# A change to a kernel

A Trainium2 kernel in raw Bass. Each change is traced through the code before it is run; then its result is given, and at the end why.

## The inputs

From the reference program:

~~~python
D_MODEL = 2048
BATCH = 1
SEQ = 256
DEPTH = 1
CHUNK = 64
N_META = 16
HEAD_DIM = 128
SB_HEADS = 8
FOX_HEADS = 8
SB_WIDTH = SB_HEADS * HEAD_DIM
FOX_WIDTH = FOX_HEADS * HEAD_DIM
MIX_WIDTH = SB_WIDTH + FOX_WIDTH
C_IN = 3 * SB_WIDTH + 4 * FOX_WIDTH + FOX_HEADS
Q_BLOCK = 128
PEER_HEADS = 8
PEER_TOPK = 16
N_KEYS = 128
N_EXPERTS = N_KEYS * N_KEYS
D_KEY = 256
PEER_BLOCK = 128
EPS = 1e-6
N_ATTN_HEADS = 8
ATTN_WIDTH = N_ATTN_HEADS * HEAD_DIM
MOBA_BLOCK = 256
MOBA_TOPK = 3
Q_CHUNK = 32
ROPE_THETA = 10000.0
SSM_WIDTH = D_MODEL // 2
SSM_GROUP = 16
SSM_GROUPS = SSM_WIDTH // SSM_GROUP
SSM_STATE = 64
FFN_HIDDEN = 5632
CONV_WIDTH = 3
N_BRANCHES = 2
N_MOD = 6
IN_WIDTH = 3 * ATTN_WIDTH + SSM_WIDTH + N_BRANCHES * D_MODEL
NEG_INF = -1e30
_drawn_inputs = setup_inputs
def setup_inputs(seed=0):
    out = dict(first_inputs(seed))
    for name, value in second_inputs(seed + 1).items():
        if name != "x":
            out[name + "_2"] = value
    return out
def setup_inputs(seed=0):
    import zlib
    import numpy as np
    out = dict(_drawn_inputs(seed))
    spreads = {}
    factors = {'fox_q_gain': 4.75,
     'fox_k_gain': 5.353,
     'sb_out_gain': 2.991,
     'fox_out_gain': 4.491,
     'norm_ffn': 2.714,
     'b_mod_2': 7.94,
     'norm1_g_2': 8.0,
     'q_norm_g_2': 8.0,
     'k_norm_g_2': 8.0,
     'ssm_lambda_re_2': 64.0,
     'ssm_lambda_im_2': 64.0,
     'ssm_log_dt_2': 64.0,
     'ssm_b_re_2': 64.0,
     'ssm_b_im_2': 64.0,
     'ssm_c_re_2': 64.0,
     'ssm_c_im_2': 64.0,
     'w_glu_2': 3.336,
     'b_glu_2': 196.793,
     'norm2_g_2': 8.0,
     'conv_b_2': 33.473}
    for name, (base, spread) in spreads.items():
        noise = np.random.default_rng([zlib.crc32(name.encode()), seed]).standard_normal(out[name].shape)
        drawn = base * np.exp(spread * noise) if base else spread * noise
        out[name] = __import__('jax').numpy.asarray(drawn.astype(out[name].dtype))
    for name, factor in factors.items():
        out[name] = (out[name] * factor).astype(out[name].dtype)
    return out
~~~

## The kernel

This version passes the check below. Parts that the changes do not touch are left out, as marked.

~~~python
from contextlib import ExitStack, contextmanager
import numpy as np
import concourse.bass as bass
from concourse import mybir
F32 = mybir.dt.float32
F32R = mybir.dt.float32r
BF16 = mybir.dt.bfloat16
I32 = mybir.dt.int32
U32 = mybir.dt.uint32
ALU = mybir.AluOpType
ACT = mybir.ActivationFunctionType
AX = mybir.AxisListType
P = 128
SEQ = 256
META = 16
KEYS = META + SEQ
D = 2048
KC = D // P
HEADS = 8
# ... lines 20 to 30 left out
N_MOD = 6
MOD_FIRST = 3
MOD_RING = 4
# ... lines 34 to 45 left out
STREAM = [("w_in", 112), ("w_out", 32), ("w_query", 32), ("peer_u", 256), ("peer_v", 256), ("w_in_2", 128),
          ("w_glu", 8), ("w_attn_br", 16), ("w_ssm_br", 16), ("w_out_2", 32), ("w_up", 176), ("w_down", 88)]
# ... lines 48 to 53 left out
SPLITS = {"h": 4, "merged": 8, "h2": 12, "h3": 16, "ys0": 17, "ya": 18, "ys": 20, "m2": 24, "h4": 28}
# ... lines 55 to 57 left out
    def link(self, ins):
        ins.then_inc(self.sem, 1)
        self.done += 1
        self.eng.wait_ge(self.sem, self.turn + self.done)
# ... lines 62 to 75 left out
def build(nc, d, out):
    ctx = ExitStack()
    with ctx:
# ... lines 79 to 82 left out
        at = -(-nc.sbuf_base // 32) * 32
        arena = sb("arena", [P, 2 * KC * KEYS])
        hhi = nc.alloc_sbuf_tensor_at("hhi", [P, KC, KEYS], F32R, offset=at)
        hlo = nc.alloc_sbuf_tensor_at("hlo", [P, KC, KEYS], F32R, offset=at + KC * KEYS * 4)
        def split_view(name, offset, rows, row, wide):
# ... lines 88 to 105 stand in the diff
        at_big = -(-nc.sbuf_base // 32) * 32
        big = sb("big", [P, 128 * SEQ])
        ident = sb("ident", [P, P])
        ones = sb("ones", [P, P])
# ... lines 110 to 120 left out
        mod = sb("mod", [P, N_MOD * KC])
# ... lines 122 to 124 left out
        ev_first = [nc.alloc_sbuf_tensor_at("ev_first" + part, [P, SEQ], F32R, offset=at_rstd + k * KEYS * 4)
                    for k, part in enumerate(("_hi", "_lo"))]
# ... lines 127 to 137 left out
        PS = ctx.enter_context(nc.psum_tensor("PS", [P, 8, 512], F32))
# ... lines 139 to 155 left out
        xT = region(X1, KC, KEYS)
        x2 = region(128 * SEQ - KC * SEQ, KC, SEQ)
# ... lines 158 to 169 left out
        neg_wide = [region(18944 + KEYS * k, KEYS) for k in range(2)]
        seen = late[:, 0:416]
        modacc = region(19968, MOD_EARLY, D)
        modring = region(24320, MOD_RING, D)
# ... lines 174 to 181 stand in the diff
        TAIL = 88
        qx = region(TAIL * SEQ, 16, SEQ)
        sx = region((TAIL + 16) * SEQ, 2, 16, N_SUB)
        T0 = (TAIL + 32) * SEQ
# ... lines 186 to 207 left out
        s5_cos = [region(B2 + 5120 + 2048 * k, 4, SEQ) for k in range(2)]
        turned = [bst.rearrange("p a b c -> p (a b c)").rearrange("p (a b) -> p a b", a=2), region(B2, 2, SEQ)]
        a2_vn = [region(B2 + 1024 + 2560 * k, 2, SEQ) for k in range(2)]
        a2_p = [region(B2 + 1536 + 2560 * k, 2, 2, SEQ) for k in range(2)]
        a2_pt = [region(B2 + 2560 + 2560 * k, 2, 2, SEQ) for k in range(2)]
# ... lines 213 to 220 stand in the diff
        acc_t = region(0, 2, D)
        act = region(0, FC, SEQ)
        early = split_view("early", at_big + 4 * (24 * SEQ + 20), 2 * KC, 320, 320).rearrange("p (h c) w -> p h c w", h=2)
        cva = region(B2, SEQ)
# ... lines 225 to 229 left out
        quarters_used = sem("quarters_used")
# ... lines 231 to 233 left out
        banks_free = sem("banks_free")
# ... lines 235 to 273 left out
        row_ready, best_ready, best_exp, picks_done = (sem("pk_" + n) for n in "row best exp done".split())
# ... lines 275 to 294 left out
        def _(sp):
# ... lines 296 to 299 left out
            for name, halves in STREAM:
                with sp.Fori(0, halves // RING) as g:
# ... lines 302 to 304 left out
            for q in range(4):
                sp.wait_ge(y_ready, q + 1)
                sp.dma_start(out[:, 4 * q:4 * q + 4, :], x2[:, 4 * q:4 * q + 4, :]).then_inc(y_out, 16)
# ... lines 308 to 425 left out
        def _(pe):
            CUT = 240
            def three(out, hi, lo, rhi, rlo, start, stop, cut=False, **more):
                pe.matmul(out, hi, rhi, start=start, stop=False, **more)
                if cut:
                    pe.matmul(out[:, 0:CUT], hi, rlo[:, 0:CUT], start=False, stop=False, **more)
                    pe.matmul(out[:, CUT:], hi, rlo[:, CUT:], start=False, stop=False, **more)
# ... lines 433 to 438 stand in the diff
                    dense_turn(name, chunk0, width, first, inputs=inputs)
                    first += 1
                with pe.Fori(first, n) as g:
                    dense_turn(name, chunk0, width, g, cuts=cuts)
# ... lines 443 to 447 left out
            def head_sums(of, width, bank):
                for i in range(4):
                    for q in range(4):
                        o = width - of[4 * i + q].shape[-1]
                        last = pe.matmul(PS[32 * q:32 * q + 32, bank, o:width], onecol[:, 31 - i:63 - i], of[4 * i + q],
                                         start=i == 0, stop=i == 3)
                last.then_inc(head_sum, 1)
            def spread_of(n):
                row = 32 * (n % 4) + n // 4
                return ident[:, row:row + 1].to_broadcast([P, P])
            def head_spread(n, bank, of):
                pe.wait_ge(head_rstd, 1)
                pe.matmul(PS[:, bank, 0:of.shape[-1]], spread_of(n), of,
                          start=True, stop=True).then_inc(head_wide, 1)
            def dense_turn(name, chunk0, width, g, after=None, inputs=None, halves=None, shift=0, tiles=None, cuts=()):
                h0_ = FIRST[name]
                if True:
                    for c in range(4):
                        pe.wait_ge(banks_free, g * 4 + (chunk0 + c + 1))
                        for half in range(2):
                            for kc in range(8):
                                if kc % 4 == 0:
                                    pe.wait_ge(lo_ready, g * 16 + 2 * (RING + h0_ + 2 * c + half) + kc // 4 + 1)
                                    if inputs is not None and c == 0:
                                        pe.wait_ge(in_ready, inputs + 2 * half + kc // 4 + 1)
# ... lines 473 to 478 stand in the diff
                                if kc % 4 == 3:
                                    last.then_inc(quarters_used, 1)
                        if after is not None:
                            after(c)
            def dense_step(name, chunk0, c, inputs=None, width=SEQ, cut=False):
                h0_ = FIRST[name]
                hi, lo = (t[:, :, KEYS - width:] for t in (hhi, hlo)) if name == "w_in" else (in_hi_, in_lo_)
                pe.wait_ge(banks_free, 4 + chunk0 + c - 1)
                for half in range(2):
                    for kc in range(8):
# ... lines 489 to 492 left out
                        at_ = slice(kc * P, (kc + 1) * P)
                        last = three(PS[:, c % 2, 0:width], whi[:, half, at_], wlo[:, half, at_],
                                     hi[:, half * 8 + kc, :], lo[:, half * 8 + kc, :],
                                     half == 0 and kc == 0, half == 1 and kc == 7, cut and half == 0 and kc == 3)
                        if kc % 4 == 3:
                            last.then_inc(quarters_used, 1)
            def dense_half(name, chunk0, hi, lo, cuts=()):
                h0_ = FIRST[name]
                with pe.Fori(0, dict(STREAM)[name] // 8) as g:
                    for c in range(8):
                        pe.wait_ge(banks_free, g * 8 + (chunk0 + c + 1))
                        for kc in range(8):
                            if kc % 4 == 0:
                                pe.wait_ge(lo_ready, g * 16 + 2 * (RING + h0_ + c) + kc // 4 + 1)
                            at_ = slice(kc * P, (kc + 1) * P)
                            last = three(PS[:, (c + 2) % 4, 0:SEQ], whi[:, c % 2, at_], wlo[:, c % 2, at_],
                                         hi[:, kc, :], lo[:, kc, :], kc == 0, kc == 7, c in cuts and kc == 3)
                            if kc % 4 == 3:
                                last.then_inc(quarters_used, 1)
            def spread(name, turns, staged):
                h0_ = FIRST[name]
                def body(g, opening, cut):
                    for b in range(4):
                        pe.wait_ge(stage_lo, g * 4 + (staged + b + 1))
                        for half in range(2):
                            if opening and b == 0 and half == 1:
                                pe.wait_ge(banks_free, 4 + 336 + 2 * FC)
                            for m in range(8):
# ... lines 521 to 523 left out
                                at_ = slice(m * P, (m + 1) * P)
                                last = three(PS[:, (mm // 2 + 4) % 8, (mm % 2) * SEQ:(mm % 2 + 1) * SEQ], whi[:, half, at_],
                                             wlo[:, half, at_], dn_hi[:, b % 2, :], dn_lo[:, b % 2, :],
                                             opening and b == 0 and mm % 2 == 0, False, cut and b == 1 and mm == 5,
                                             skip_group_check=True)
                                if m % 4 == 3:
                                    last.then_inc(quarters_used, 1)
# ... lines 531 to 535 left out
            def spread_tokens(name, turns, staged, cuts):
                h0_ = FIRST[name]
                def body(g, opening, cut=False):
                    for b in range(4):
                        opens = opening and b == 0
                        e_hi, e_lo = ev_first if opens else (ev_hi[:, b % 2, :], ev_lo[:, b % 2, :])
                        pe.wait_ge(stage_lo, g * 4 + (staged + b + 1))
                        for half in range(2):
                            if opens:
                                pe.wait_ge(banks_free, 4 + 88 + N_SUB - 2 + 2 * half)
                            for q in range(2):
                                pe.wait_ge(lo_ready, g * 16 + 2 * (RING + h0_ + 2 * b + half) + q + 1)
                                for t in range(2):
                                    o_ = slice(t * P, (t + 1) * P)
                                    for side in range(2):
                                        bank = PS[:, t * 4 + half * 2 + q, side * SEQ:(side + 1) * SEQ]
                                        at_ = slice((2 * q + side) * SEQ, (2 * q + side + 1) * SEQ)
                                        pe.matmul(bank, e_hi[:, o_], whi[:, half, at_], start=opens and side == 0,
                                                  stop=False, skip_group_check=True)
                                        if cut and b == 1 and half == 0 and q == 1 and t == 0 and side == 0:
                                            for part in (slice(0, CUT), slice(CUT, SEQ)):
                                                pe.matmul(bank[:, part], e_hi[:, o_],
                                                          wlo[:, half, (2 * q + side) * SEQ + part.start:(2 * q + side) * SEQ + part.stop],
                                                          start=False, stop=False, skip_group_check=True)
                                        else:
                                            pe.matmul(bank, e_hi[:, o_], wlo[:, half, at_], start=False, stop=False,
                                                      skip_group_check=True)
                                        last = pe.matmul(bank, e_lo[:, o_], whi[:, half, at_], start=False,
                                                         stop=False, skip_group_check=True)
                                last.then_inc(quarters_used, 1)
                body(0, True)
                for at, until in zip((0,) + cuts, cuts + (turns,)):
# ... lines 568 to 571 left out
            def mod_sum_rows(acc, count, bank):
                for i in range(count // 4):
                    for q in range(4):
                        n = count // 4 * q + i
                        last = pe.matmul(PS[32 * q:32 * q + 32, bank, 0:P], onecol[:, 31 - i:63 - i], acc[:, n * P:(n + 1) * P],
                                         start=i == 0, stop=i == count // 4 - 1)
                last.then_inc(mod_rowed, 1)
            def mod_turn(turn, bank):
                pe.wait_ge(mod_kept, turn)
                pe.transpose(PS[:, bank, P:2 * P], mod_rows, ident[:, :]).then_inc(mod_summed, 1)
            def keep_warm(n, bank):
                for _ in range(n):
                    pe.matmul(PS[:, bank, 0:P], ones[:, :], ones[:, :], start=True, stop=True)
# ... lines 585 to 607 left out
            def fox_weights_turned(h):
# ... lines 609 to 611 left out
                for k, at_ in enumerate((META, second + META, second + META + P)):
                    pe.transpose(PS[:, 2, k * P:(k + 1) * P], fox_P[:, at_:at_ + P], ident[:, :])
                for t, at_ in enumerate((0, second)):
                    last = pe.transpose(PS[0:META, 3, t * P:(t + 1) * P], fox_P[:, at_:at_ + META], ident[:, :])
# ... lines 616 to 628 left out
            def sb_scores(h):
                pe.wait_ge(banks_free, 4 + 24 + 3 * h + 2)
                pe.wait_ge(sb_logw, h)
                for j, (a, b, q) in enumerate(Z):
                    last = pe.matmul(PS[:, 5, a:b], sb_k[:, h % 2, j * P:(j + 1) * P], sb_q[:, h % 2, q:SEQ], start=True, stop=True)
                last.then_inc(sb_z, 1)
            def sb_later(h):
                pe.wait_ge(sb_log, h + 1)
                for j, (a, b, q) in enumerate(Z):
# ... lines 638 to 648 left out
            def sb_values(h):
# ... lines 650 to 652 left out
                for j, (a, b, q) in enumerate(Z):
# ... lines 654 to 709 left out
                dense_step("w_in", 0, c, 0 if c == 0 else None, SEQ if narrow(c) else KEYS)
                beside_in(c)
            pe.wait_ge(modw_used, MOD_EARLY * KC + MOD_RING)
            keep_warm(10, 6)
# ... lines 714 to 728 stand in the diff
                    mod_sum_rows(modacc.rearrange("p a b -> p (a b)"), MOD_EARLY * KC, 6)
                if n == 3:
                    mod_turn(1, 6)
            def squares_after(c):
                if c == 0:
                    sum_squares(sq0[:, :, META:], squares_mid, added_mid)
            asked = ((ask_hi[:, 0:8, :], ask_lo[:, 0:8, :]), (ask_hi[:, 8:, :], ask_lo[:, 8:, :]))
            dense_turn("w_query", 72, SEQ, 0, squares_after, None, asked, tiles=ask_low, cuts=(1,))
# ... lines 737 to 752 left out
            dense_turn("peer_u", 88, SEQ, 0, mod_after, SPLITS["merged"], cuts=(1,))
            dense("peer_u", 88, SEQ, (1, 17), cuts=(1,))
            mod_turn(2, 7)
            dense("peer_u", 88, SEQ, (17, 18), cuts=(1,))
# ... lines 757 to 786 left out
            def read_out(n):
# ... lines 788 to 790 left out
                for k, (part, of) in enumerate(((0, ta), (2, tb), (1, q_), (1, p))):
# ... lines 792 to 861 left out
            pe.wait_ge(in_ready, SPLITS["ys0"])
            dense_half("w_glu", 280, ysh, ysl, cuts=(1,))
            pe.wait_ge(in_ready, SPLITS["ya"])
            dense_half("w_attn_br", 288, at_hi, at_lo, cuts=(1,))
            pe.wait_ge(in_ready, SPLITS["ys"])
# ... lines 867 to 873 stand in the diff
                    half = kc // 8
                    if kc % 4 == 0:
                        pe.wait_ge(lo_ready, 2 * (RING + FIRST["w_up"] + 8 * g + 2 * c + half) + kc // 4 % 2 + 1)
                    if g == 0 and c == 0 and (kc == 0 or kc >= 12):
                        pe.wait_ge(early_lo, max(kc + 2, 13))
                    at_ = slice(kc % 8 * P, (kc % 8 + 1) * P)
                    last = three(PS[:, c, 0:SEQ + 2], whi[:, half, at_], wlo[:, half, at_], early[:, 0, kc, 0:SEQ + 2],
                                 early[:, 1, kc, 0:SEQ + 2], kc == 0, kc == KC - 1)
                    if kc % 4 == 3:
                        last.then_inc(quarters_used, 1)
# ... lines 884 to 888 left out
            dense_turn("w_up", 336, SEQ, EARLY // 4, inputs=SPLITS["m2"], cuts=(1,))
# ... lines 890 to 892 left out
        def _(sc):
            s = Steps(sc, act_steps)
            f = sc.activation
            def split(g, first, n):
                for k in range(2):
                    m = first + n + k
                    sc.wait_ge(raw_in[m % RING], g * 32 + 16 * (m // RING + 1))
                    for q in range(2):
                        sc.wait_ge(quarters_used, g * 16 + (2 * m + q + 1))
                        f(whi[:, m % PAIRS, quarter(q)], raw[:, m % RING, quarter(q)], ACT.Copy).then_inc(hi_ready, 1)
            def copy_out(name, chunk0, tiles, at, dst, func, width):
                with sc.Fori(0, tiles // 4) as g:
                    for k in range(4):
                        split(g, FIRST[name] + 2 * at, 2 * k + 2)
                        sc.wait_ge(quarters_used, g * 16 + 2 * (PAIRS + FIRST[name] + 2 * (at + k + 1)))
                        f(dst(g * 4 + (at + k)), PS[:, k, 0:width], func).then_inc(banks_free, 1)
            def copy_squares(name, dst, squares_to, width, turns=(0, 4)):
                with sc.Fori(*turns) as g:
                    for k in range(4):
                        split(g, FIRST[name], 2 * k + 2)
                        sc.wait_ge(quarters_used, g * 16 + 2 * (PAIRS + FIRST[name] + 2 * (k + 1)))
# ... lines 914 to 922 left out
            def split_input(n, src, base, group, o, shift=None):
                for k in range(src.shape[1] // group):
                    sc.wait_ge(in_f32, n + k + 1)
                    if shift is not None:
                        for c in range(base + k * group, base + (k + 1) * group):
                            i = f(in_hi_[:, c, :], src[:, c - base, :], ACT.Identity, bias=shift(c))
                        i.then_inc(in_hi, 1)
                        continue
                    f((hhi if o == 0 else at_hi)[:, base + k * group:base + (k + 1) * group, :], src[:, k * group:(k + 1) * group, :],
                      ACT.Copy).then_inc(in_hi, 1)
            def spread_in(name, turns, of, staged, last, lead=0, of_lead=None, beside=None):
                def body(g, end, of, to=None):
                    for k in range(4):
                        if not (end and k == 3):
                            sc.wait_ge(quarters_used, g * 16 + 2 * (PAIRS + FIRST[name] + 2 * k))
                            if name == "peer_v":
                                sc.wait_ge(gated, g * 4 + (k + 2))
                            f((ev_hi if name == "peer_v" else dn_hi)[:, (k + 1) % 2, :], to if to is not None and k == 3 else of(g * 4 + (k + 1)),
# ... lines 941 to 943 left out
                if lead:
                    with sc.Fori(0, lead - 1) as g:
                        body(g, False, of_lead)
                    body(lead - 1, False, of_lead, of(4 * lead))
                    sc.wait_ge(stage_lo, 4 * lead)
                    sc.dma_start(x2[:, :, :], d["x1"]).then_inc(x1_back, 16)
                if beside is not None:
                    for g in range(lead, 9):
                        body(g, False, of)
                        beside(g)
                    lead = 9
                with sc.Fori(lead, turns - 1) as g:
# ... lines 956 to 963 left out
            for m in range(2):
                sc.wait_ge(raw_in[m], 16)
                sc.wait_ge(quarters_used, 2 * m + 2)
                f(whi[:, m, :], raw[:, m, :], ACT.Copy).then_inc(hi_ready, 2)
# ... lines 968 to 971 left out
            def split_quarter(m, q):
                if q == 0:
                    sc.wait_ge(raw_in[m % RING], 16 * (m // RING + 1))
                sc.wait_ge(quarters_used, 2 * m + q + 1)
                f(whi[:, m % PAIRS, quarter(q)], raw[:, m % RING, quarter(q)], ACT.Copy).then_inc(hi_ready, 1)
# ... lines 977 to 979 left out
            def beside_in(c):
# ... lines 981 to 996 left out
                if c == 34:
                    sc.wait_ge(modw_used, MOD_EARLY * KC + MOD_RING)
                    sc.dma_start(xT[:, :, :], d["x"]).then_inc(x0_again, 16)
# ... lines 1000 to 1043 left out
                if c == 53:
                    sc.wait_ge(in_f32, SPLITS["h"] + 1)
                    f(fox_hi[:, 0:4, :], fox_y[:, 0:4, :], ACT.Copy).then_inc(in_hi, 1)
                    sc.wait_ge(mvar, 2)
                    f(rstd[:, 1, 0:SEQ], rstd[:, 1, 0:SEQ], ACT.Sqrt).then_inc(mrstd, 1)
            for c in range(56):
# ... lines 1050 to 1052 left out
                else:
                    split_half(112)
                    sc.wait_ge(in_f32, SPLITS["h"] + 3)
                    f(fox_hi[:, 4:7, :], fox_y[:, 4:7, :], ACT.Copy).then_inc(in_hi, 1)
                    sc.wait_ge(quarters_used, 2 * (PAIRS + 2 * 55 + 1))
                    f(sb_hi, sb_y, ACT.Copy).then_inc(in_hi, 1)
                sc.wait_ge(quarters_used, 2 * (PAIRS + 2 * (c + 1)))
# ... lines 1060 to 1077 left out
            f(fox_hi[:, 7, :], fox_y[:, 7, :], ACT.Copy).then_inc(in_hi, 1)
            split_half(113)
            for c in range(KC):
                split(0, FIRST["w_out"], 2 * c + 2)
                sc.wait_ge(banks_free, 4 + 56 + c + 1)
                f(ask_hi[:, c, :], xT[:, c, META:], ACT.Copy, scale=vecs[:, V_FFN + c:V_FFN + c + 1]).then_inc(ask_high, 1)
                f(sq0[:, c, META:], xT[:, c, META:], ACT.Square).then_inc(squares_mid, 1)
            sc.dma_start(d["x1"], xT[:, :, META:]).then_inc(x1_saved, 16)
            def high_tiles(k):
                sc.wait_ge(in_f32, SPLITS["merged"] + k + 1)
                f(tok_hi[:, 4 * k:4 * k + 4, :], hm[:, 4 * k:4 * k + 4, :], ACT.Copy).then_inc(in_hi, 1)
# ... lines 1089 to 1101 left out
            def gelus(g, start, k):
                split(g, FIRST["peer_u"] + 2 * start, 2 * k + 2)
                sc.wait_ge(quarters_used, g * 16 + 2 * (PAIRS + FIRST["peer_u"] + 2 * (start + k + 1)))
# ... lines 1105 to 1145 left out
            for q in range(4):
                sc.wait_ge(quarters_used, 2 * (PAIRS + FIRST["w_in_2"]) - 3 + q)
                f(acc_t[:, 0, q * 512:(q + 1) * 512], PS[:, q, :], ACT.Copy).then_inc(acc_copied_a, 1)
            for q in range(4):
                sc.wait_ge(x2_ready, q + 1)
                f(sqb[:, 4 * q:4 * q + 4, :], x2[:, 4 * q:4 * q + 4, :], ACT.Square).then_inc(squares_pv, 1)
# ... lines 1152 to 1209 left out
            for c in range(64):
# ... lines 1211 to 1216 left out
                sc.wait_ge(quarters_used, 2 * (PAIRS + FIRST["w_in_2"] + 2 * (c + 1)))
# ... lines 1218 to 1230 left out
            for k in range(8):
                if k % 2 == 0:
                    split(0, FIRST["w_glu"], k + 2)
                sc.wait_ge(quarters_used, 2 * (PAIRS + FIRST["w_glu"] + k + 1))
# ... lines 1235 to 1238 left out
            for k in range(16):
# ... lines 1240 to 1244 left out
                if k in (4, 5):
                    part = slice(4 * (k - 4), 4 * (k - 4) + 4)
                    sc.wait_ge(in_f32, SPLITS["ya"] + k - 3)
                    f(ya_hi[:, part, :], p2[:, 24 + 4 * (k - 4):28 + 4 * (k - 4), :], ACT.Copy).then_inc(in_hi, 1)
# ... lines 1249 to 1258 left out
            f(early[:, 0, :, SEQ:SEQ + 2], mod[:, 48:64].unsqueeze(2).to_broadcast([P, KC, 2]), ACT.Copy).then_inc(early_hi, 1)
            for c in range(KC):
                split(0, FIRST["w_out_2"], 2 * c + 2)
                sc.wait_ge(banks_free, 4 + 320 + c + 1)
                f(early[:, 0, c, 0:SEQ], x2[:, c, :], ACT.Copy, scale=gmod[:, c:c + 1]).then_inc(early_hi, 1)
                f(sqb[:, c, :], x2[:, c, :], ACT.Square).then_inc(squares_end, 1)
# ... lines 1265 to 1279 left out
            for c in range(EARLY + 4):
# ... lines 1281 to 1289 left out
                for t in tiles_at(c):
                    sc.wait_ge(plain_tile, t + 1)
                    f(up_hi[:, t, :], h2b[:, t, :], ACT.Identity, bias=mod[:, 48 + t:49 + t]).then_inc(high_tile, 1)
# ... lines 1293 to 1295 left out
            sc.wait_ge(quarters_used, 2 * (PAIRS + FIRST["w_up"] + 2 * (EARLY + 4)))
            pre(EARLY + 3)
            silu(EARLY + 3)
            def up_turn(g, end=False):
                for k in range(4):
                    if end and k == 3:
                        sc.wait_ge(quarters_used, 2 * (PAIRS + FIRST["w_down"] - 2) + 1)
                        f(dn_hi[:, 0, :], act[:, 0, :], ACT.Copy).then_inc(stage_hi, 1)
                    split(g, FIRST["w_up"], 2 * k + 2)
                    sc.wait_ge(quarters_used, g * 16 + 2 * (PAIRS + FIRST["w_up"] + 2 * (k + 1)))
# ... lines 1306 to 1317 left out
        def _(dv):
# ... lines 1319 to 1324 left out
            def split(g, first, n):
                for k in range(2):
                    m = first + n + k
                    for q in range(2):
                        dv.wait_ge(hi_ready, g * 16 + (2 * m + q + 1))
                        dv.tensor_tensor(wlo[:, m % PAIRS, quarter(q)], raw[:, m % RING, quarter(q)],
                                         whi[:, m % PAIRS, quarter(q)], ALU.subtract).then_inc(lo_ready, 1)
# ... lines 1332 to 1400 left out
            def head_scale(n, bank, of, gain):
                dv.wait_ge(head_wide, n + 1)
                dv.scalar_tensor_tensor(of, of, gain, PS[:, bank, 0:of.shape[-1]], ALU.mult, ALU.mult).then_inc(qk_ready, 1)
# ... lines 1404 to 1413 left out
            dv.memset(gmod[:, 15:16], 0.0).then_inc(quarters_used, 2 * PAIRS)
            dv.memset(small[:, 27:28], 0.0).then_inc(banks_free, 4)
            dv.memset(small[:, 28:29], 0.0).then_inc(modw_used, MOD_RING)
            for n, one in enumerate((s5_gel, ma_free, ma_free, rot_done, act_ready)):
# ... lines 1418 to 1428 left out
            def keep_mod_rows(turn, bank):
                dv.wait_ge(mod_rowed, turn)
                dv.tensor_copy(mod_rows, PS[:, bank, 0:P]).then_inc(mod_kept, 1)
            def add_mod(first, count, bank):
                by_four = lambda v: v.rearrange("p (q r) -> p q r", q=4)
                return dv.tensor_tensor(by_four(mod[:, first:first + count]), by_four(PS[:, bank, P:2 * P])[:, :, 0:count // 4],
                                        by_four(vecs[:, V_BMOD + first:V_BMOD + first + count]), ALU.add)
            dv.wait_ge(c_ready, 1)
            def accumulate(part, kc, acc, row):
                dv.wait_ge(modw_in[kc % MOD_RING], part * (KC // MOD_RING * 16) + (kc // MOD_RING + 1) * 16)
                dv.wait_ge(modw_used, part * KC + (kc + MOD_RING))
                if kc == 0:
                    i = dv.tensor_scalar(acc, row, small[:, 8:9], None, ALU.mult)
                else:
                    i = dv.scalar_tensor_tensor(acc, row, small[:, 8 + kc:9 + kc], acc, ALU.mult, ALU.add)
                i.then_inc(modw_used, 1)
            def split_quarter(m, q):
                dv.wait_ge(hi_ready, 2 * m + q + 1)
                dv.tensor_tensor(wlo[:, m % PAIRS, quarter(q)], raw[:, m % RING, quarter(q)],
                                 whi[:, m % PAIRS, quarter(q)], ALU.subtract).then_inc(lo_ready, 1)
# ... lines 1449 to 1484 left out
            def beside_in(c):
# ... lines 1486 to 1488 left out
                if c == 3:
                    dv.wait_ge(flog, 1)
                    for q in range(4):
                        rows = slice(32 * q, 32 * q + HEADS)
                        dv.tensor_copy(rstd[rows, 1, 0:KEYS], PS[rows, 5, 0:KEYS]).then_inc(flog_kept, 1)
# ... lines 1494 to 1546 left out
                if c in (54, 55):
                    if c == 54:
                        dv.wait_ge(in_hi, SPLITS["h"] + 1)
                        dv.tensor_tensor(fox_lo[:, 0:4, :], fox_y[:, 0:4, :], fox_hi[:, 0:4, :], ALU.subtract).then_inc(in_ready, 1)
# ... lines 1551 to 1563 left out
            dv.tensor_tensor(fox_lo[:, 4:7, :], fox_y[:, 4:7, :], fox_hi[:, 4:7, :], ALU.subtract)
            dv.wait_ge(in_hi, SPLITS["h"] + 3)
            dv.tensor_tensor(sb_lo, sb_y, sb_hi, ALU.subtract)
# ... lines 1567 to 1569 left out
            dv.tensor_tensor(fox_lo[:, 7, :], fox_y[:, 7, :], fox_hi[:, 7, :], ALU.subtract).then_inc(in_ready, 3)
            split_half(113)
            dv.wait_ge(x0_again, 16)
            def ask_low_tile(c):
                dv.wait_ge(ask_high, c + 1)
                dv.scalar_tensor_tensor(ask_lo[:, c, :], xT[:, c, META:], vec(V_FFN + c), ask_hi[:, c, :],
                                        ALU.mult, ALU.subtract).then_inc(ask_low, 1)
            for c in range(KC):
                if c == 2:
                    keep_mod_rows(1, 6)
                split_half(FIRST["w_out"] + 2 * c + 2)
                if c > 0:
# ... lines 1582 to 1588 stand in the diff
            dv.wait_ge(banks_free, 4 + 72)
            ask_low_tile(KC - 1)
            def low_tiles(k):
                dv.wait_ge(in_hi, SPLITS["merged"] + k + 1)
                tiles = slice(4 * k, 4 * k + 4)
                dv.tensor_tensor(tok_lo[:, tiles, :], hm[:, tiles, :], tok_hi[:, tiles, :], ALU.subtract).then_inc(in_ready, 1)
            def plain_tiles(k):
                for c in range(4 * k, 4 * k + 4):
                    i = dv.scalar_tensor_tensor(hm[:, c, :], xT[:, c, META:], vec(V_FFN + c), rstd[:, 0, 0:SEQ], ALU.mult, ALU.mult)
                i.then_inc(in_f32, 1)
            for c in range(KC):
# ... lines 1600 to 1616 left out
                for n in (() if c == 0 else (0, 1) if c == 1 else (c,)):
                    dv.wait_ge(quarters_used, 2 * (PAIRS + FIRST["w_query"] + 2 * (n + 1)))
                    dv.tensor_tensor(qx[:, n, :], PS[:, n % 4, 0:SEQ], rstd[:, 0, 0:SEQ], ALU.mult).then_inc(banks_free, 1)
            v1, v2, vb = (small_t[:, k, :] for k in range(3))
            def low(u, n):
                m, q = FIRST["peer_u"] + 2 + n // 2, n % 2
                dv.wait_ge(hi_ready, u * 16 + (2 * m + q + 1))
                dv.tensor_tensor(wlo[:, m % PAIRS, quarter(q)], raw[:, m % RING, quarter(q)],
                                 whi[:, m % PAIRS, quarter(q)], ALU.subtract).then_inc(lo_ready, 1)
# ... lines 1626 to 1698 left out
            link(dv.scalar_tensor_tensor(gmod[:, :], mod[:, 16:32], 1.0, vecs[:, V_N1:V_N1 + KC], ALU.add, ALU.mult))
# ... lines 1700 to 1703 left out
            def beside_values(g, k):
# ... lines 1705 to 1735 left out
                if 14 <= g < 30 and k < 3:
                    part, kc = divmod(3 * (g - 14) + k, KC)
                    acc, row = modlate[:, part, :], modring_late[:, kc % MOD_RING, :]
# ... lines 1739 to 1741 left out
                    if kc == 0:
                        i = dv.tensor_scalar(acc, row, small[:, 8:9], None, ALU.mult)
                    else:
                        i = dv.scalar_tensor_tensor(acc, row, small[:, 8 + kc:9 + kc], acc, ALU.mult, ALU.add)
                    i.then_inc(modw_used, 1)
            spread_in("peer_v", N_SUB // 4, lambda j: ga[:, j - 16, :], 0, False, 4, lambda j: ga[:, j + 112, :], beside_values)
            for q in range(4):
                dv.wait_ge(quarters_used, 2 * (PAIRS + FIRST["w_in_2"]) - 3 + q)
                move(acc_t[:, 1, q * 512:(q + 1) * 512], PS[:, 4 + q, :]).then_inc(acc_copied_v, 1)
            dv.wait_ge(x1_back, 16)
            for q in range(4):
                dv.wait_ge(acc_turned, q + 1)
                for a in range(2):
                    part = x2[:, 4 * q + 2 * a:4 * q + 2 * a + 2, :]
# ... lines 1756 to 1759 left out
            normalise(3, SEQ, x2, h2b, SPLITS["h2"], lambda c: gmod[:, c:c + 1], lambda c: mod[:, c:c + 1], 1)
# ... lines 1761 to 1913 left out
            for k in range(16):
# ... lines 1915 to 1920 left out
                if k in (6, 7):
                    part = slice(4 * (k - 6), 4 * (k - 6) + 4)
                    dv.wait_ge(in_hi, SPLITS["ya"] + k - 5)
                    dv.tensor_tensor(ya_lo[:, part, :], p2[:, 24 + 4 * (k - 6):28 + 4 * (k - 6), :], ya_hi[:, part, :],
                                     ALU.subtract).then_inc(in_ready, 1)
                dv.wait_ge(quarters_used, 2 * (PAIRS + FIRST["w_attn_br"] + k + 1))
# ... lines 1927 to 1929 left out
            def merged_low(q):
                hi, lo = (t[:, 4 * q:4 * q + 4, :] if q < 2 else m[:, 4 * q - 8:4 * q - 4, :]
                          for t, m in ((mg_hi, mhi), (mg_lo, mlo)))
                dv.wait_ge(in_hi, SPLITS["ys"] + q + 1)
                dv.tensor_tensor(lo, h2b[:, 4 * q:4 * q + 4, :], hi, ALU.subtract).then_inc(in_ready, 1)
            for k in range(16):
# ... lines 1936 to 1938 left out
                dv.wait_ge(quarters_used, 2 * (PAIRS + FIRST["w_ssm_br"] + k + 1))
# ... lines 1940 to 1952 left out
            link(dv.scalar_tensor_tensor(gmod[:, :], mod[:, 64:80], 1.0, vecs[:, V_N2:V_N2 + KC], ALU.add, ALU.mult))
            dv.wait_ge(early_hi, 1)
            dv.tensor_tensor(early[:, 1, :, SEQ:SEQ + 2], mod[:, 48:64].unsqueeze(2).to_broadcast([P, KC, 2]),
                             early[:, 0, :, SEQ:SEQ + 2], ALU.subtract).then_inc(early_lo, 1)
            def early_low(c):
                dv.wait_ge(early_hi, c + 2)
                dv.scalar_tensor_tensor(early[:, 1, c, 0:SEQ], x2[:, c, :], gmod[:, c:c + 1], early[:, 0, c, 0:SEQ],
                                        ALU.mult, ALU.subtract).then_inc(early_lo, 1)
            for c in range(KC):
                split_half(FIRST["w_out_2"] + 2 * c + 2)
                if c > 0:
# ... lines 1964 to 1970 stand in the diff
            def scaled(n):
                dv.wait_ge(quarters_used, 2 * (PAIRS + FIRST["w_up"] + 2 * (n + 1)))
                dv.tensor_copy(up_base[:, n:n + 1], PS[:, n % 4, SEQ:SEQ + 1])
                dv.tensor_tensor(PS[:, n % 4, 0:SEQ], PS[:, n % 4, 0:SEQ], rstd[:, 0, 0:SEQ], ALU.mult).then_inc(up_scaled, 1)
# ... lines 1975 to 1984 left out
            def plain(t):
                dv.scalar_tensor_tensor(h2b[:, t, :], x2[:, t, :], gmod[:, t:t + 1], rstd[:, 0, 0:SEQ],
                                        ALU.mult, ALU.mult).then_inc(plain_tile, 1)
            def low_part(t):
                dv.wait_ge(high_tile, t + 1)
                i = dv.scalar_tensor_tensor(up_lo[:, t, :], h2b[:, t, :], mod[:, 48 + t:49 + t], up_hi[:, t, :],
# ... lines 1991 to 2017 left out
            def up_turn(g, end=False):
                for k in range(4):
                    if end and k == 3:
                        dv.wait_ge(stage_hi, N_SUB + 1)
                        dv.tensor_tensor(dn_lo[:, 0, :], act[:, 0, :], dn_hi[:, 0, :], ALU.subtract).then_inc(stage_lo, 1)
# ... lines 2023 to 2037 left out
            for q in range(4):
                dv.wait_ge(quarters_used, 2 * (PAIRS + TOTAL) - 3 + q)
                for c in range(4 * q, 4 * q + 4):
                    i = dv.scalar_tensor_tensor(x2[:, c, :], PS[:, (c // 2 + 4) % 8, (c % 2) * SEQ:(c % 2 + 1) * SEQ],
                                                mod[:, 80 + c:81 + c], x2[:, c, :], ALU.mult, ALU.add)
                i.then_inc(y_ready, 1)
INPUTS = ("x", "vecs", "convw", "w_f", "keys", "pos", "lam", "s5_b", "s5_c", "w_mod") + tuple(n for n, _ in STREAM)
def kernel(x, meta_tokens, norm_mix, w_in, b_forget, fox_q_gain, fox_k_gain, sb_out_gain, fox_out_gain, w_out,
           norm_ffn, peer_w_query, peer_sub_keys, peer_u, peer_v, c_2, positions_2, w_mod_2, b_mod_2, norm1_g_2,
           w_in_2, q_norm_g_2, k_norm_g_2, ssm_lambda_re_2, ssm_lambda_im_2, ssm_log_dt_2, ssm_b_re_2, ssm_b_im_2,
           ssm_c_re_2, ssm_c_im_2, ssm_d_2, w_glu_2, b_glu_2, w_attn_br_2, w_ssm_br_2, w_out_2, norm2_g_2, w_up_2,
# ... lines 2049 to 2059 left out
    rows = np.concatenate([np.asarray(meta_tokens), np.asarray(x)[0]], axis=0)
    a["x"] = rows.reshape(KEYS, KC, P).transpose(2, 1, 0)
    half = P // 2
# ... lines 2063 to 2088 left out
    a["w_out_2"] = chunks(np.asarray(w_out_2)[0])
# ... lines 2090 to 2098 left out
    for part, (b, c) in enumerate(((ssm_b_re_2, ssm_c_re_2), (ssm_b_im_2, ssm_c_im_2))):
# ... lines 2100 to 2119 left out
~~~

## The check

Each version is built for the chip and then run in the instruction-level simulator with its race detector on. The run must end, and the outputs must be finite and agree with the reference within bounds. A version can fail by a data race, a semaphore race, a deadlock, NaN or inf, wrong values, a read of memory that it has not written, or a refusal by the build. The simulator fills memory that was never written with NaN and refuses most reads of bytes that still belong to an earlier tile. The race detector takes semaphore waits and drains, with what follows from them, as order. Queue order serves between TensorE's matmuls and transposes, except in the row-tile case below; on another engine it does not order a compute instruction's write after an earlier compute instruction's read, whatever the distance. It also counts as data races, when nothing orders them, two engines on one PSUM bank and 32-partition quadrant, reads included; two matmuls from different row tiles of one tiling mode into one bank and quadrant; and two Pool instructions in which different Q7 cores both read or both write the same 16 partitions, the cores being counted from each operand's start partition. A wait on an engine's compute instruction covers its earlier compute instructions. Most reads of SBUF or PSUM bytes last written under another tensor's name are refused, padding included.

## Change 1, to the kernel above

~~~diff
--- before.py
+++ after.py
@@ -88,18 +88,22 @@
             lead = offset % 32 // 4
             whole = nc.alloc_sbuf_tensor_at(name, [P, lead + rows * row], F32R, offset=offset - 4 * lead)
             return whole[:, lead:lead + rows * row].rearrange("p (a b) -> p a b", a=rows)[:, :, 0:wide]
-        def parts(name, rows, beyond, row=SEQ):
-            return [split_view(name + part, at + k * KC * KEYS * 4 + beyond, rows, row, SEQ)
-                    for k, part in enumerate(("_hi", "_lo"))]
-        sb_hi, sb_lo = parts("sb_parts", 8, 192)
-        tok_hi, tok_lo = parts("tok_parts", KC, 192)
-        in_hi_, in_lo_ = parts("in_parts", KC, 192)
-        ya_hi, ya_lo = parts("ya_parts", 8, 192)
-        at_hi, at_lo = parts("at_parts", 8, 8 * SEQ * 4 + 192)
-        mg_hi, mg_lo = parts("mg_parts", 8, 8 * SEQ * 4 + 192)
-        up_hi, up_lo = parts("up_parts", KC, 192)
-        dn_hi, dn_lo = parts("dn_parts", 2, 192)
-        ev_hi, ev_lo = parts("ev_parts", 2, 64)
+        def both_parts(name, offset, gap, rows, row=SEQ):
+            lead = offset % 32 // 4
+            whole = nc.alloc_sbuf_tensor_at(name, [P, lead + 2 * gap], F32R, offset=offset - 4 * lead)
+            return whole[:, lead:].rearrange("p (h x) -> p h x", h=2)[:, :, 0:rows * row].rearrange("p h (a b) -> p a h b", a=rows)
+        def parts(name, rows, beyond):
+            both = both_parts(name, at + beyond, KC * KEYS, rows)
+            return both[:, :, 0, :], both[:, :, 1, :], both
+        sb_hi, sb_lo, sb_both = parts("sb_parts", 8, 192)
+        tok_hi, tok_lo, tok_both = parts("tok_parts", KC, 192)
+        in_hi_, in_lo_, in_both = parts("in_parts", KC, 192)
+        ya_hi, ya_lo, ya_both = parts("ya_parts", 8, 192)
+        at_hi, at_lo, at_both = parts("at_parts", 8, 8 * SEQ * 4 + 192)
+        mg_hi, mg_lo, mg_both = parts("mg_parts", 8, 8 * SEQ * 4 + 192)
+        up_hi, up_lo, up_both = parts("up_parts", KC, 192)
+        dn_hi, dn_lo, dn_both = parts("dn_parts", 2, 192)
+        ev_hi, ev_lo, ev_both = parts("ev_parts", 2, 64)
         raw = sb("raw", [P, RING, HALF])
         whi = sb("whi", [P, PAIRS, HALF], F32R)
         wlo = sb("wlo", [P, PAIRS, HALF], F32R)
@@ -174,8 +178,8 @@
         modring_mid, modmid = region(16 * KEYS, 2, D), region(12592, D)
         ask_hi = split_view("ask_hi", at_big + 4 * 8496, KC, SEQ, SEQ)
         ask_lo = split_view("ask_lo", at_big + 4 * 14640, KC, SEQ, SEQ)
-        fox_hi = split_view("fox_hi", at_big + 4 * 24304, 8, SEQ, SEQ)
-        fox_lo = split_view("fox_lo", at_big + 4 * 26352, 8, SEQ, SEQ)
+        fox_both = both_parts("fox_both", at_big + 4 * 24304, 8 * SEQ, 8)
+        fox_hi, fox_lo = fox_both[:, :, 0, :], fox_both[:, :, 1, :]
         hm = region(0, KC, SEQ)
         up_base = small_t[:, 0:2, :].rearrange("p a b -> p (a b)")
         ga = region(0, N_SUB, SEQ)
@@ -213,8 +217,8 @@
         ysh = split_view("ysh", at_big + 4 * (B2 + 6192), 8, SEQ, SEQ)
         ysl = split_view("ysl", at_big + 4 * (B2 + 8240), 8, SEQ, SEQ)
         glug = region(B2, 8, SEQ)
-        mhi = split_view("mhi", at_big + 4 * (8 * SEQ - 16), 8, SEQ, SEQ)
-        mlo = split_view("mlo", at_big + 4 * (16 * SEQ - 16), 8, SEQ, SEQ)
+        m_both = both_parts("m_both", at_big + 4 * (8 * SEQ - 16), 8 * SEQ, 8)
+        mhi, mlo = m_both[:, :, 0, :], m_both[:, :, 1, :]
         mtmp = region(B2 + 2048, 2, SEQ)
         h2b = region(B2 + 2560, KC, SEQ)
         sqb = region(B2 + 6656, KC, SEQ)
@@ -433,6 +437,10 @@
                 else:
                     pe.matmul(out, hi, rlo, start=False, stop=False, **more)
                 return pe.matmul(out, lo, rhi, start=False, stop=stop, **more)
+            def merged(bank, hi, lo, both, start, stop):
+                halves = bank.rearrange("p (a b) -> p a b", a=2)
+                pe.matmul(halves, hi, both, start=start, stop=False)
+                return pe.matmul(halves[:, 1, :], lo, both[:, 0, :], start=False, stop=stop)
             def dense(name, chunk0, width, turns=None, inputs=None, cuts=()):
                 first, n = turns or (0, dict(STREAM)[name] // 8)
                 if inputs is not None:
@@ -473,6 +481,12 @@
                                 if tiles is not None and c == 0 and (half + kc == 0 or half * 8 + kc >= 12):
                                     pe.wait_ge(tiles, max(half * 8 + kc + 1, 12))
                                 at_ = slice(kc * P, (kc + 1) * P)
+                                if name == "w_out_2":
+                                    last = merged(PS[:, (c + shift) % 4, :], whi[:, half, at_], wlo[:, half, at_], halves[half][:, kc],
+                                                  half == 0 and kc == 0, half == 1 and kc == 7)
+                                    if kc % 4 == 3:
+                                        last.then_inc(quarters_used, 1)
+                                    continue
                                 hi, lo = tuple(t[:, half * 8:, :] for t in ((tok_hi, tok_lo) if name == "peer_u" else (up_hi, up_lo))) if halves is None else halves[half]
                                 last = three(PS[:, (c + shift) % 4, 0:width], whi[:, half, at_], wlo[:, half, at_], hi[:, kc, :], lo[:, kc, :],
                                              half == 0 and kc == 0, half == 1 and kc == 7, c in cuts and half == 0 and kc == 3)
@@ -714,15 +728,15 @@
             for n in range(KC):
                 pe.wait_ge(banks_free, 56 + n + 1)
                 for half in range(2):
-                    hi, lo = (fox_hi, fox_lo) if half == 0 else (sb_hi, sb_lo)
+                    both = fox_both if half == 0 else sb_both
                     for kc in range(8):
                         if kc % 4 == 0:
                             pe.wait_ge(lo_ready, 2 * (RING + FIRST["w_out"] + 2 * n + half) + kc // 4 + 1)
                             if n == 0:
                                 pe.wait_ge(in_ready, SPLITS["h"] + 2 * half + kc // 4 + 1)
                         at_ = slice(kc * P, (kc + 1) * P)
-                        last = three(PS[:, (n + 2) % 4, 0:SEQ], whi[:, half, at_], wlo[:, half, at_], hi[:, kc, :], lo[:, kc, :],
-                                     half == 0 and kc == 0, half == 1 and kc == 7, n in (1, 4) and half == 0 and kc == 3)
+                        last = merged(PS[:, (n + 2) % 4, :], whi[:, half, at_], wlo[:, half, at_], both[:, kc],
+                                      half == 0 and kc == 0, half == 1 and kc == 7)
                         if kc % 4 == 3:
                             last.then_inc(quarters_used, 1)
                 if n == 0:
@@ -867,7 +881,7 @@
             dense_half("w_ssm_br", 304, ya_hi, ya_lo, cuts=(1,))
             for g in range(4):
                 dense_turn("w_out_2", 320, SEQ, g, None, SPLITS["ys"] if g == 0 else None,
-                           ((mg_hi, mg_lo), (mhi, mlo)), shift=2, cuts=(1,) if g == 0 else ())
+                           (mg_both, m_both), shift=2)
             def early_chunk(g, c):
                 pe.wait_ge(banks_free, 336 + 4 * g + c + (3 if g == 0 and c < 2 else 1))
                 for kc in range(KC):
@@ -1582,7 +1596,8 @@
                     ask_low_tile(c - 1)
                 split_half(FIRST["w_out"] + 2 * c + 3)
                 dv.wait_ge(quarters_used, 2 * (PAIRS + FIRST["w_out"] + 2 * (c + 1)))
-                dv.tensor_tensor(xT[:, c, META:], xT[:, c, META:], PS[:, (c + 2) % 4, 0:SEQ], ALU.add).then_inc(banks_free, 1)
+                link(dv.tensor_tensor(xT[:, c, META:], xT[:, c, META:], PS[:, (c + 2) % 4, 0:SEQ], ALU.add))
+                dv.tensor_tensor(xT[:, c, META:], xT[:, c, META:], PS[:, (c + 2) % 4, SEQ:], ALU.add).then_inc(banks_free, 1)
                 if c in MID_ADDED:
                     kc = MID_ADDED.index(c)
                     accumulate(MOD_EARLY, kc, modmid[:, :], modring_mid[:, kc % 2, :])
@@ -1964,7 +1979,9 @@
                     early_low(c - 1)
                 split_half(FIRST["w_out_2"] + 2 * c + 3)
                 dv.wait_ge(quarters_used, 2 * (PAIRS + FIRST["w_out_2"] + 2 * (c + 1)))
-                dv.scalar_tensor_tensor(x2[:, c, :], PS[:, (c + 2) % 4, 0:SEQ], mod[:, 32 + c:33 + c], x2[:, c, :],
+                link(dv.scalar_tensor_tensor(x2[:, c, :], PS[:, (c + 2) % 4, 0:SEQ], mod[:, 32 + c:33 + c], x2[:, c, :],
+                                             ALU.mult, ALU.add))
+                dv.scalar_tensor_tensor(x2[:, c, :], PS[:, (c + 2) % 4, SEQ:], mod[:, 32 + c:33 + c], x2[:, c, :],
                                         ALU.mult, ALU.add).then_inc(banks_free, 1)
             dv.wait_ge(banks_free, 4 + 336)
             early_low(KC - 1)
~~~

### Trace

1. The hunks in order.
 - `both_parts`/`parts`: each hi/lo pair becomes one tensor, with views [P, rows, 2, 256].
 - `fox_both` and `m_both` replace four split views in `big`.
 - `merged` is a new PE helper. It issues one 512-column matmul and one 256-column matmul per K tile.
 - `dense_turn` gets a branch for `w_out_2`.
 - The `w_out` loop reads `fox_both`/`sb_both` and writes all 512 columns of bank (n+2)%4.
 - The `w_out_2` call passes `(mg_both, m_both)` and drops its cuts.
 - The DVE adds for `w_out` and `w_out_2` become two instructions each, the first one through `link`.

2. Do the addresses stay the same? `parts` uses gap KC*KEYS = 16*272 = 4352 elements, or 17408 bytes. Hi starts at `at + beyond` and lo at `at + beyond + 17408`, matching the old `at + k * KC * KEYS * 4 + beyond`.
 - The offsets 192, 64 and 8384 are multiples of 32, and so is `at`, so `lead` is 0.
 - For fox, 24304 + 8*256 = 26352, the old `fox_lo`; 97216/32 = 3038, so lead is 0.
 - For m, 2032 + 2048 = 4080 = 16*256-16, the old `mlo`; 8128/32 = 254.
 Every hi and lo row lands where it did.

3. Does the slice fit the gap? The largest case is 16 rows, 4096 elements of 4352. In fox and m, 2048 of 2048 are used. `whole[:, lead:]` has 2*gap elements, which divides by h=2. The rearrange gives steps a=256, h=gap, b=1. `[:, :, 0, :]` then yields the old [P, rows, 256] shape.

4. The declared extent grows. `at_parts` and `mg_parts` begin at 8384 and declare 34816 bytes, so they run 8384 bytes past the arena into the next allocation. Is any byte there accessed? The last lo element ends at 8384 + 17408 + 8192 = 33984, under 34816. For the 192 group with 16 rows it ends at 192 + 17408 + 16384 = 33984 too. Only the declaration overhangs. `hhi` and the others already overlay `arena`, so overlap is accepted. Whether a placed tensor moves the allocation base is not printed.

5. Names: who writes the bytes the PE reads?
 - ACT writes `fox_hi[:, 0:4, :]`, `fox_hi[:, 4:7, :]`, `fox_hi[:, 7, :]` and `sb_hi`, and DVE writes the matching lo views. All are now views of `fox_both` or `sb_parts`.
 - For `w_out_2`, `merged_low` picks `mg_lo` for q<2 and `mlo` for q=2,3, views of `mg_parts` and `m_both`.
 One name is both written and read in each case.

6. Input order for `w_out`, n=0. Half 0 kc 0 waits `SPLITS["h"] + 1`, and `both[:, 0]` reads rows 0 of hi and lo. DVE increments after lo 0:4, itself after `in_hi`. At kc 4 the value +2 is needed. It arrives only with `fox_lo[:, 7, :]...then_inc(in_ready, 3)`, which follows 4:7 and the sb lo write. Half 1 needs +3 and +4 from the same increment. The merged operand reads no row sooner than the old three matmuls did; hi and lo of one kc were both read after the same wait. It steps from hi row kc to lo row kc without touching the rows between.

7. Input order for `w_out_2`, g=0, c=0: `inputs + 2 * half + kc // 4 + 1` gives `ys`+1, +2, +3, +4. `merged_low(q)` increments once per four tiles. Half 0 kc 4 needs q=1, and half 1 kc 0 needs q=2. These agree.

8. Is the new matmul legal? The moving operand `both[:, kc]` is [128, 2, 256] with a step of 4352 or 2048, inside 16 bits. That makes 512 columns, one full PSUM bank in fp32, and the Trainium skill's TensorE page allows 512 moving columns for all dtypes. The output `halves` is [128, 2, 256], equal in shape. `lo` against `both[:, 0, :]` is [128, 256] into `halves[:, 1, :]`. At that point `both` is already indexed by kc, so index 0 is the hi half.

9. Arithmetic and written bits. At half 0 kc 0, start=True clears the bank and writes columns 0:256 = whi·rhi and 256:512 = whi·rlo. Then wlo·rhi with start=False adds to 256:512, where the bits are set. At kc 7 of half 0 and a middle tile such as half 1 kc 3, start is False and both matmuls add. The final sum of the two halves equals the old three products. The Trainium skill's PSUM page describes exactly this behaviour of set bits.

10. The stop flag: the first matmul always has stop=False, and the last stop=True covers only columns 256:512. Could this leave a group open? On the chip `last_mm` has no effect. The group check is not printed. The passing `three` already writes sub-ranges (`out[:, 0:CUT]`) inside one group without `skip_group_check`, but it stops on the full range. So the final partial stop is only partly covered by that precedent. There is only one start per bank use, and it covers everything later written, unlike `spread`, which starts on one half.

11. Does anything live in columns 256:512 of banks 0 to 3? `mod_sum_rows` and `mod_turn` use bank 6 here. The fox transposes in banks 2 and 3 come earlier on PE. A concurrent reader of those banks would already have collided with the old start, because conflicts count by bank and quadrant. No printed line keeps live data there.

12. Bank reuse for `w_out`: n=4 returns to bank 2 and waits `banks_free` ≥ 61. With 4 initial and 56 from `w_in`, that is the release by chunk 0. The release sits on the second DVE add, and a wait on it covers the first. For `w_out_2`, c=0 waits 321 = 4 + 317, so chunk 316 (k=12, bank 2) has been copied. One increment per chunk remains, so the later constants `4 + 72` and `4 + 336` hold.

13. DVE pair: the first add writes `xT[:, c, META:]` and the second reads it. The Vector page warns that the queue does not make a same-engine read-after-write safe. `link` does `then_inc(self.sem, 1)` and then `self.eng.wait_ge(self.sem, self.turn + self.done)`, which closes it. The loops are Python `range(KC)`, so `done` advances properly, adding 16 in each. The `w_out_2` pair computes x2 + a·m, then + b·m, with one PSUM input each. Both are legal.

14. Other readers of the partial result: ACT reads `xT[:, c, META:]` after `banks_free` ≥ 4+56+c+1, and `x2[:, c, :]` after 4+320+c+1, both after the second add. `link` waits only on DVE itself, so no cycle forms.

15. `continue` in the `w_out_2` branch skips only the tail, and its own `quarters_used` increment at kc 3 and 7 keeps four per chunk. `after` is None there. `w_out` keeps its increments, and removing cuts takes no semaphore with it.

16. Weighing: no printed line breaks. The riskiest access is the second DVE add reading what the first one wrote, closed by `link`'s wait. What remains open is the partial stop and the overhanging declaration; neither is shown to fail. The forecast is a pass.

Verdict before the run: it passes the check (chance of passing: 79 in 100).

### Result

The version passed the check. It also gave the right result on a Trainium2 chip.

## Why change 1 passed

A near version read memory that it had not written, or went out of bounds:

~~~text
RuntimeError: Attempt to read data for sbuf tensor fox_both_77 (id: 55) accessed memory that's potentially conflicting with
  - fox_hi_75 (line 89, 
~~~

From that version to this one:

~~~diff
--- before.py
+++ after.py
@@ -89,22 +89,20 @@
             whole = nc.alloc_sbuf_tensor_at(name, [P, lead + rows * row], F32R, offset=offset - 4 * lead)
             return whole[:, lead:lead + rows * row].rearrange("p (a b) -> p a b", a=rows)[:, :, 0:wide]
-        def parts(name, rows, beyond, row=SEQ):
-            return [split_view(name + part, at + k * KC * KEYS * 4 + beyond, rows, row, SEQ)
-                    for k, part in enumerate(("_hi", "_lo"))]
         def both_parts(name, offset, gap, rows, row=SEQ):
             lead = offset % 32 // 4
             whole = nc.alloc_sbuf_tensor_at(name, [P, lead + 2 * gap], F32R, offset=offset - 4 * lead)
             return whole[:, lead:].rearrange("p (h x) -> p h x", h=2)[:, :, 0:rows * row].rearrange("p h (a b) -> p a h b", a=rows)
-        sb_hi, sb_lo = parts("sb_parts", 8, 192)
-        tok_hi, tok_lo = parts("tok_parts", KC, 192)
-        in_hi_, in_lo_ = parts("in_parts", KC, 192)
-        ya_hi, ya_lo = parts("ya_parts", 8, 192)
-        at_hi, at_lo = parts("at_parts", 8, 8 * SEQ * 4 + 192)
-        mg_hi, mg_lo = parts("mg_parts", 8, 8 * SEQ * 4 + 192)
-        up_hi, up_lo = parts("up_parts", KC, 192)
-        dn_hi, dn_lo = parts("dn_parts", 2, 192)
-        ev_hi, ev_lo = parts("ev_parts", 2, 64)
-        in_both = both_parts("in_both", at + 192, KC * KEYS, KC)
-        half_both = both_parts("half_both", at + 8 * SEQ * 4 + 192, KC * KEYS, 8)
+        def parts(name, rows, beyond):
+            both = both_parts(name, at + beyond, KC * KEYS, rows)
+            return both[:, :, 0, :], both[:, :, 1, :], both
+        sb_hi, sb_lo, sb_both = parts("sb_parts", 8, 192)
+        tok_hi, tok_lo, tok_both = parts("tok_parts", KC, 192)
+        in_hi_, in_lo_, in_both = parts("in_parts", KC, 192)
+        ya_hi, ya_lo, ya_both = parts("ya_parts", 8, 192)
+        at_hi, at_lo, at_both = parts("at_parts", 8, 8 * SEQ * 4 + 192)
+        mg_hi, mg_lo, mg_both = parts("mg_parts", 8, 8 * SEQ * 4 + 192)
+        up_hi, up_lo, up_both = parts("up_parts", KC, 192)
+        dn_hi, dn_lo, dn_both = parts("dn_parts", 2, 192)
+        ev_hi, ev_lo, ev_both = parts("ev_parts", 2, 64)
         raw = sb("raw", [P, RING, HALF])
         whi = sb("whi", [P, PAIRS, HALF], F32R)
@@ -181,7 +179,6 @@
         ask_hi = split_view("ask_hi", at_big + 4 * 8496, KC, SEQ, SEQ)
         ask_lo = split_view("ask_lo", at_big + 4 * 14640, KC, SEQ, SEQ)
-        fox_hi = split_view("fox_hi", at_big + 4 * 24304, 8, SEQ, SEQ)
-        fox_lo = split_view("fox_lo", at_big + 4 * 26352, 8, SEQ, SEQ)
         fox_both = both_parts("fox_both", at_big + 4 * 24304, 8 * SEQ, 8)
+        fox_hi, fox_lo = fox_both[:, :, 0, :], fox_both[:, :, 1, :]
         hm = region(0, KC, SEQ)
         up_base = small_t[:, 0:2, :].rearrange("p a b -> p (a b)")
@@ -220,8 +217,7 @@
         ysh = split_view("ysh", at_big + 4 * (B2 + 6192), 8, SEQ, SEQ)
         ysl = split_view("ysl", at_big + 4 * (B2 + 8240), 8, SEQ, SEQ)
+        glug = region(B2, 8, SEQ)
         m_both = both_parts("m_both", at_big + 4 * (8 * SEQ - 16), 8 * SEQ, 8)
-        glug = region(B2, 8, SEQ)
-        mhi = split_view("mhi", at_big + 4 * (8 * SEQ - 16), 8, SEQ, SEQ)
-        mlo = split_view("mlo", at_big + 4 * (16 * SEQ - 16), 8, SEQ, SEQ)
+        mhi, mlo = m_both[:, :, 0, :], m_both[:, :, 1, :]
         mtmp = region(B2 + 2048, 2, SEQ)
         h2b = region(B2 + 2560, KC, SEQ)
@@ -733,5 +729,5 @@
                 pe.wait_ge(banks_free, 56 + n + 1)
                 for half in range(2):
-                    both = fox_both if half == 0 else in_both
+                    both = fox_both if half == 0 else sb_both
                     for kc in range(8):
                         if kc % 4 == 0:
@@ -886,5 +882,5 @@
             for g in range(4):
                 dense_turn("w_out_2", 320, SEQ, g, None, SPLITS["ys"] if g == 0 else None,
-                           (half_both, m_both), shift=2)
+                           (mg_both, m_both), shift=2)
             def early_chunk(g, c):
                 pe.wait_ge(banks_free, 336 + 4 * g + c + (3 if g == 0 and c < 2 else 1))
~~~

The change most easily breaks over which tensor name owns the bytes that `merged` reads. Its moving operand `both[:, kc]` spans a hi row and a lo row, and both must have been written under the name that is read. The line that ensures this is `fox_hi, fox_lo = fox_both[:, :, 0, :], fox_both[:, :, 1, :]`. ACT's copies into `fox_hi` and DVE's subtractions into `fox_lo` therefore write `fox_both` itself. `parts` returns `both[:, :, 0, :], both[:, :, 1, :], both` for `sb_parts` and `mg_parts`, and `mhi, mlo` are views of `m_both`.

In the near version `fox_hi` and `fox_lo` were separate `split_view` tensors at the addresses of `fox_both`. Its message says that the read of `fox_both_77` conflicts with `fox_hi_75`. The same split stood between `in_both` and `sb_parts`, `half_both` and `mg_parts`, and `m_both` and `mhi`/`mlo`. These would likely be refused too (not run). The deciding rule is the stated check that most reads of bytes last written under another tensor's name are refused; the message confirms it. The addresses agree, since 24304 + 2048 = 26352, so the near version's fault is likely the checker's only.

The sums hold as well. One start clears the written bits of the whole bank and overwrites all 512 columns, the lo product adds into columns 256:512, and `link` puts a wait between the two dependent DVE adds.

The trace in hindsight. The forecast was right. Step 5 decided it: it asked who writes the bytes that the PE reads and found views of one tensor. The recount agrees: 8384 + 17408 + 8192 = 33984, 61 = 4 + 56 + 1, and 321 = 4 + 317.

Step 5 rests partly on left-out lines, since ACT's hi writes for `w_out_2` are not printed. Step 11 also rests partly on unseen readers. Step 16 ranked the DVE pair as the riskiest access, while the near run shows that the name was a real trap. The result settles step 10's doubt about the partial stop and step 4's doubt about the overhanging declarations, as far as the build and the simulator go. The chip run gave the right result too.

To carry over. When two placed tensors are joined so that one operand can span both, check that the last writer of every byte it reads goes through a view of the joined tensor; most reads of bytes last written under a second name are refused by this checker, even at equal addresses.
